# A change to a kernel

A Trainium2 kernel in raw Bass. Each change is traced through the code before it is run; then its result is given, and at the end why.

## The inputs

From the reference program:

~~~python
D_MODEL = 1024
BATCH = 1
SEQ = 256
DEPTH = 2
DEC_BATCH = 8
DEC_SEQ = 4
PAST_LEN = 256
PAGE_SIZE = 128
POOL_WIDTH = D_MODEL // 4
POOL_WINDOWS = (2, 4, 8, 16)
POOL_GROUPS = len(POOL_WINDOWS)
POOL_GROUP_WIDTH = POOL_WIDTH // POOL_GROUPS
POOL_BUF = max(POOL_WINDOWS) - 1
CONV_WIDTH = D_MODEL // 4
CONV_K = 31
CONV_BUF = CONV_K - 1
ATT_HEADS = 4
ATT_HEAD_DIM = D_MODEL // 8
ATT_WIDTH = ATT_HEADS * ATT_HEAD_DIM
ROT_DIM = ATT_HEAD_DIM // 4
ROPE_THETA = 500000.0
MOBA_BLOCK = 256
MOBA_TOPK = 3
MOBA_QUERY_ROWS = 128
MIX_WIDTH = POOL_WIDTH + CONV_WIDTH + ATT_WIDTH
IN_WIDTH = POOL_WIDTH + 2 * CONV_WIDTH + 3 * ATT_WIDTH
N_MEM = 256
MEM_HEADS = 4
MEM_HEAD_DIM = D_MODEL // MEM_HEADS
D_FF = ((8 * D_MODEL // 3 + 127) // 128) * 128
EPS = 1e-6
kernel_name = 'hybrid_pool_conv_moba_decoder_step'
~~~

The reference program's inputs, by name, type and shape:

~~~text
x_prompt: float32 [1, 256, 1024]
x_sample: float32 [8, 4, 1024]
cache_att_k: float32 [2, 20, 128, 4, 128]
cache_att_v: float32 [2, 20, 128, 4, 128]
cache_mem_k: float32 [2, 8, 256, 4, 256]
cache_mem_v: float32 [2, 8, 256, 4, 256]
state_pool: float32 [2, 8, 15, 256]
state_conv: float32 [2, 8, 30, 256]
page_table: int32 [8, 2]
mem_prompt: float32 [1, 256, 1024]
ln_ffn1: float32 [2, 1024]
w_ffn1_in: float32 [2, 1024, 5632]
w_ffn1_out: float32 [2, 2816, 1024]
ln_mix: float32 [2, 1024]
w_in: float32 [2, 1024, 2304]
pool_w: float32 [2, 4, 64, 64]
pool_scale: float32 [2, 256]
conv_dw_w: float32 [2, 31, 256]
conv_dw_b: float32 [2, 256]
conv_ln_g: float32 [2, 256]
conv_ln_b: float32 [2, 256]
conv_pw_w: float32 [2, 256, 256]
conv_pw_b: float32 [2, 256]
att_q_norm: float32 [2, 128]
att_k_norm: float32 [2, 128]
w_out: float32 [2, 1024, 1024]
ln_cross: float32 [2, 1024]
ln_mem: float32 [2, 1024]
w_cq: float32 [2, 1024, 1024]
w_ckv: float32 [2, 1024, 2048]
cq_norm: float32 [2, 256]
ck_norm: float32 [2, 256]
w_co: float32 [2, 1024, 1024]
ln_ffn2: float32 [2, 1024]
w_ffn2_in: float32 [2, 1024, 5632]
w_ffn2_out: float32 [2, 2816, 1024]
~~~

## The kernel

This version passes the check below. Parts that the changes do not touch are left out, as marked.

~~~python
from contextlib import ExitStack
import numpy as np
import concourse.bass as bass
from concourse import mybir
F32 = mybir.dt.float32
F32R = mybir.dt.float32r
I32 = mybir.dt.int32
ACT = mybir.ActivationFunctionType
ALU = mybir.AluOpType
AX = mybir.AxisListType
P = 128
D_MODEL, SEQ, DEPTH, SAMPLES, NEW, PAST, PAGE = 1024, 256, 2, 8, 4, 256, 128
TS = SAMPLES * NEW
T = SEQ + TS
KD = D_MODEL // P
D_FF = ((8 * D_MODEL // 3 + 127) // 128) * 128
KF = D_FF // P
POOL_W, CONV_W, HEADS, DH = 256, 256, 4, 128
ATT_W = HEADS * DH
WINDOWS = (2, 4, 8, 16)
PBUF, CONV_K = max(WINDOWS) - 1, 31
CBUF = CONV_K - 1
N_MEM, MDH = 256, 256
PAGES = PAST // PAGE
ROPE_DIM, THETA = DH // 4, 500000.0
EPS = 1e-6
MASKED = -1e30
PX = PBUF + SEQ + SAMPLES * (PBUF + NEW)
CX = CBUF + SEQ + SAMPLES * (CBUF + NEW)
ROWS = SAMPLES * HEADS * NEW
COLS = {}
# ... lines 32 to 35 left out
N_CONST = _at
PROWS = {}
# ... lines 38 to 43 left out
N_PROWS = _at
PARAMS_BY_POOL = ("conv_dw_w", "conv_dw_b", "conv_ln_g", "conv_ln_b", "conv_pw_b")
PARAMS_BY_ACT = tuple(_n for _n in PROWS if _n not in PARAMS_BY_POOL)
CX_ORDER = []
# ... lines 48 to 50 left out
MIX_ORDER = (["state_in"] + ["win"] * 6 + ["qk_stat", "win"] + ["qk_root"] * 4 + ["win"] + ["rope"] * 2 + ["att_k"] + ["rope"] * 2 + ["att_s", "att_k", "att_s"]
             + ["att_k"] * 2 + ["win"] + ["att_k"] * 2 + ["att_pt"] * 2 + ["att_k"] * 2 + ["tok"] * 3 + ["pool", "state_out"]
             + ["att_o"] * 2 + ["pw", "att_so"])
WIN_COLUMNS = (1, 2, 3, 4, 5, 6, 0, 7, 8)
UNITS, TURNS = {}, {}
# ... lines 56 to 65 left out
N_UNITS = _u
RING_UNITS = N_UNITS + N_UNITS % 2
N_TURNS = _t
assert N_TURNS % 2 == 0
ROPE_ORDER = (0, 2, 1, 3)
FIRST = 0
UNIT = 2048
OUT_PARTS = (8, 8, KF - 16)
def shape_constants():
    c = np.zeros((P, N_CONST), np.float32)
    def put(name, a):
        c[:a.shape[0], COLS[name][0]:COLS[name][0] + a.shape[1]] = a
# ... lines 78 to 86 left out
    inv, first = np.zeros((P, 2), np.float32), np.zeros((P, 2, max(WINDOWS)), np.float32)
    for g, win in enumerate(WINDOWS):
        rows = slice(64 * (g % 2), 64 * (g % 2) + 64)
# ... lines 90 to 101 left out
def trunk_kernel(nc, a, o):
    with ExitStack() as ctx:
        cursor = [nc.sbuf_base + (-nc.sbuf_base) % 64]
        def at(name, shape, dt, offset):
            return nc.alloc_sbuf_tensor_at(name, [P, *shape], dt, offset=offset)
        def region(n_elems):
            start = cursor[0]
            cursor[0] += 4 * n_elems
            cursor[0] += (-cursor[0]) % 32
            return start
        def sb(name, shape, dt=F32):
            return at(name, shape, dt, region(int(np.prod(shape))))
# ... lines 114 to 166 left out
        win_a = at("win_a", [PX], F32, kt_at + 8192)
        win_b = at("win_b", [PX], F32, kt_at + 8192 + 1696)
        win_c = at("win_c", [PX], F32, kt_at + 8192 + 2 * 1696)
# ... lines 170 to 177 left out
        def az(name, shape):
            start = zpos[0]
            zpos[0] += (4 * int(np.prod(shape)) + 31) // 32 * 32
            assert zpos[0] <= arena + 8 * KF * T, name
            return at(name, shape, F32, start)
# ... lines 183 to 187 left out
        pxt = az("pool_ext", [2, PX])
# ... lines 189 to 201 left out
        G = ctx.enter_context(nc.psum_tensor("pairs", [P, 2, 2, 512], F32))
        M = ctx.enter_context(nc.psum_tensor("fixed", [P, 4, 512], F32))
        SCORES, STAT, OUTS, NEWS = 0, 1, 2, 3
        def sem(name):
            return ctx.enter_context(nc.semaphore(name))
# ... lines 207 to 222 left out
        pooled, fresh_ready = sem("pooled"), sem("fresh_ready")
        kv_landed = [sem(f"kv_landed{i}") for i in range(4)]
        conv_new_done = sem("conv_new_done")
# ... lines 226 to 229 left out
        r_ready, pool_in, y_rounded = sem("r_ready"), sem("pool_in"), sem("y_rounded")
# ... lines 231 to 242 left out
        sp_passed, pool_passed, pe_passed = sem("sp_passed"), sem("pool_passed"), sem("pe_passed")
        x_sample_rows = mem_kt[0:TS, 1, 0:4, :].rearrange("p k c -> p (k c)")
        def cc(name, parts=P):
            return const[0:parts, COLS[name][0]:COLS[name][1]]
        ident = cc("ident")
        def par(L, name, k=0):
            r = PROWS[name][0] + k
            return prm_all[:, L, r:r + 1]
        def ap(t, offset, dims, parts=P, part0=0):
            full = t[part0:part0 + parts]
            return bass.AP(tensor=full.tensor, offset=full.offset + offset, ap=[[full.ap[0][0], parts], *dims])
        def into_row(h):
            at_h = COLS["pick"][0] + KD - 1 - h
            return const[:, at_h:at_h + KD]
        def from_row(h):
            return ap(const, COLS["ident"][0] + h, [[0, P]], KD)
        def conv_new(c):
            return cxt[:, c, CBUF + SEQ:].rearrange("p (b r) -> p b r", b=SAMPLES)
        sm = lambda i, n=1: small[:, i:i + n]
        eps = sm(0)
        def pool_diff(c):
            return pool_d[:, c, :]
        def diagonal(c):
            return ap(diag, c * SAMPLES * HEADS * TS, [[HEADS * TS + NEW, SAMPLES], [TS, HEADS], [1, NEW]])
        def spread_q(dve, att):
            for d in range(1 if att else 2):
                src = ap(z, (0 if att else d * T) + SEQ, [[NEW, SAMPLES], [T if att else 2 * T, HEADS], [1, NEW]])
                last = dve.tensor_copy(diagonal(d), src)
            last.then_inc(q_diag_ready, 1)
        def spread_p(dve):
            for c in range(2):
                ins = dve.tensor_copy(diagonal(c), M[:, SCORES, c * P:(c + 1) * P].rearrange("p (h b t) -> p b h t", h=HEADS, b=SAMPLES))
            return ins
        def head_rows(h):
            return slice(TS * h, TS * h + TS)
        def normalise_probs(dve, L, exp_sem, exp_value, tile, parts, done):
            dve.wait_ge(exp_sem, exp_value)
            dve.reciprocal(sm(48, 8), sm(24, 8))
            dve.drain()
            for h in range(HEADS):
                for c, s in enumerate(parts):
                    dve.tensor_scalar(tile[:, h, s], tile[:, h, s], sm(48 + 2 * h + c), None, ALU.mult).then_inc(done, 1)
        def raw_value(L, i, u):
            per_layer = RING_UNITS // 2 - (u % 2) * (RING_UNITS - N_UNITS)
            return 32 * (L * per_layer + i + u // 2 + 1)
        def half_value(L, i, u, half):
            return L * (2 * RING_UNITS) + i * 4 + (2 * u + half + 1)
        def half_inc(u, half):
            return 1 + (2 * (RING_UNITS - N_UNITS) if (u == N_UNITS - 1 and half) else 0)
        def turn_value(L, i, t):
            return L * N_TURNS + i * 2 + (t + 1)
        def passed(L, i, t):
            return turn_value(L, i, t) + 2
# ... lines 296 to 308 left out
        def chunks_of(u):
            for f in ("f1out", "f2out"):
                if UNITS[f] <= u < UNITS[f] + 12:
                    return OUT_PARTS[(u - UNITS[f]) % 3]
            return 8
        def kv_slot(n):
            return n % 2 + (2 if n >= SAMPLES and n % 4 >= 2 else 0)
        def by_act(mem, n):
            return not mem and (2 <= n < SAMPLES + 2 or n in (SAMPLES + 4, SAMPLES + 5))
        def kv_sem(mem, n):
            return act_landed[n % 2] if by_act(mem, n) else kv_landed[kv_slot(n)]
        def kv_value(L, mem, n):
            sizes = [(m, i, PAGES - (PAGES - 1) * m) for m in (False, True) for i in range(2 * SAMPLES) if kv_sem(m, i) is kv_sem(mem, n)]
            done = sum(size for m, i, size in sizes if (m, i) <= (mem, n))
            return L * (16 * sum(size for *_, size in sizes)) + 16 * done
        def page_numbers(eng, n):
            return [eng.value_load(pages[0:1, i:i + 1], min_val=0, max_val=a["cache_att_k"].shape[1] - 1)
                    for i in range((n % SAMPLES) * PAGES, (n % SAMPLES + 1) * PAGES)]
        def load_pages(eng, L, n, numbers):
            cache = a["cache_att_k"] if n < SAMPLES else a["cache_att_v"]
            tile = (att_v2 if kv_slot(n) >= 2 else att_kv)[:, n % 2]
            for c, which in enumerate(numbers):
                eng.dma_start(tile[:, c, :], cache[L, bass.ds(which, 1), :, :, :].rearrange("o p h d -> p (o h d)")
                              ).then_inc(kv_sem(False, n), 16)
        def load_params(eng, names, landed):
            for name in names:
                r, n = PROWS[name]
                src = a[name]
                if name == "conv_dw_w":
                    src = src.rearrange("l j (c p) -> (j c) l p", p=P)
                else:
                    src = src.rearrange("l (c p) -> c l p", p=P)
                eng.dma_start(param_rows[r:r + n, :, :], src).then_inc(landed, 16)
        block = ctx.enter_context(nc.Block())
        @block.sync
        def _(sp):
# ... lines 345 to 347 left out
            def load(L, i, u, src, nk=8, gates=False):
                sp.wait_ge(lo_ready, half_value(L, i, u, 1))
                sp.sem_inc(sp_passed, 1)
                dst = raw[:, u % 2, 0:nk * 256]
                if gates:
                    dst = dst.rearrange("p (k g c) -> p k g c", g=2, c=P)
                    for g in range(2):
                        sp.dma_start(dst[:, :, g, :], src[:, :, g, :]).then_inc(raw_landed[u % 2], 16)
                else:
                    sp.dma_start(dst.rearrange("p (k c) -> p k c", c=256), src).then_inc(raw_landed[u % 2], 32)
            def ffn_in(L, name, w):
                v = w.rearrange("l (k p) (g m c) -> l m p k g c", p=P, g=2, c=P)
                for j in range(2):
                    load(L, FIRST, UNITS[name] + j, v[L, j], gates=True)
                if L == 0 and name == "f1in":
                    sp.dma_start(const[:, P:], a["shape_constants"][:, P:]).then_inc(const_landed, 16)
                    sp.dma_start(rows_in[:, 1, :, :], a["mem_prompt"].rearrange("o (c p) d -> p (o c) d", p=P)).then_inc(mem_landed, 16)
                    sp.dma_start(pages[:, :], a["page_table"].rearrange("(o b) c -> o (b c)", o=1)).then_inc(pages_landed, 16)
                with sp.Fori(1, KF // 2) as i:
                    for j in range(2):
                        load(L, i, UNITS[name] + j, v[L, i * 2 + j], gates=True)
            def ffn_out(L, name, w):
                v = w.rearrange("l (k p) (m c) -> l m p k c", p=P, c=256)
                for m in range(4):
                    for n, nk in enumerate(OUT_PARTS):
                        load(L, 0, UNITS[name] + 3 * m + n, v[L, m, :, 8 * n:8 * n + nk, :], nk)
            def square(L, name, w, order):
                v = w.rearrange("l (k p) (m c) -> l m p k c", p=P, c=256)
                for n, m in enumerate(order):
                    load(L, 0, UNITS[name] + n, v[L, m])
# ... lines 378 to 387 left out
            for m in range(4):
                s = slice(2 * m * P, 2 * (m + 1) * P)
                sp.wait_ge(rows_ready, m + 1)
                sp.dma_start(o["y_prompt"].rearrange("o (c p) d -> p (o c) d", p=P)[:, :, s], y_rows[:, 0:2, s]).then_inc(final_landed, 16)
                sp.wait_ge(sample_rows_ready, m + 1)
                sp.dma_start(o["y_sample"].rearrange("b t d -> (b t) d")[:, s], y_rows[0:TS, 2, s]).then_inc(final_landed, 16)
            sp.wait_ge(final_landed, 128)
        @block.gpsimd
        def _(pool):
            pool.memset(ones[:, :], 1.0).then_inc(fills_done, 1)
            pool.memset(eps, EPS).then_inc(fills_done, 1)
            pool.memset(diag[:, :, :, :], 0.0).then_inc(fills_done, 1)
            pool.memset(pool_w[:, :, :], 0.0).then_inc(fills_done, 1)
            load_params(pool, PARAMS_BY_POOL, rows_landed)
            pool.dma_start(o["s_pool"][:, :, 0:PBUF - NEW, :], a["state_pool"][:, :, NEW:PBUF, :]).then_inc(carry_landed, 16)
            pool.dma_start(o["s_conv"][:, :, 0:CBUF - NEW, :], a["state_conv"][:, :, NEW:CBUF, :]).then_inc(carry_landed, 16)
            pool.wait_ge(pages_landed, 16)
            pool.wait_ge(fills_done, 4)
            pool.wait_ge(start_taken, 6)
            pool.wait_ge(const_landed, 16)
            def pooling(c):
                def add(out, a, b):
                    return pool.tensor_tensor(out, a, b, ALU.add)
                e = pxt[:, c, :]
                low, high = slice(0, 64), slice(64, P)
                inv = cc("inv_win")[:, c:c + 1]
                first = cc("inv_first").rearrange("p (c t) -> p c t", c=2)[:, c, :]
                w, w0 = slice(PBUF, PX), slice(PBUF, PBUF + max(WINDOWS))
                add(win_a[:, 1:], e[:, 1:], e[:, :-1])
                pool.drain()
                if c == 0:
                    sums = win_a, win_b
                    add(win_b[high, 3:], win_a[high, 3:], win_a[high, 1:-2])
                else:
                    sums = win_c, win_a
                    add(win_b[:, 3:], win_a[:, 3:], win_a[:, 1:-2])
                    pool.drain()
                    add(win_c[:, 7:], win_b[:, 7:], win_b[:, 3:-4])
                    pool.drain()
                    add(win_a[high, 15:], win_c[high, 15:], win_c[high, 7:-8])
                pool.drain()
                for g, s in zip(sums, (low, high)):
                    pool.tensor_scalar(pool_diff(c)[s, w], g[s, w], inv[s, :], None, ALU.mult)
                pool.drain()
                for g, s in zip(sums, (low, high)):
                    pool.tensor_tensor(pool_diff(c)[s, w0], g[s, w0], first[s, :], ALU.mult)
                pool.drain()
                ins = pool.tensor_tensor(pool_diff(c)[:, w], pool_diff(c)[:, w], e[:, w], ALU.subtract)
                pool.drain()
                return ins
            for L in range(DEPTH):
                pool.wait_ge(mixer_idle, L + 1)
                for g in range(4):
                    s = slice(64 * (g % 2), 64 * (g % 2) + 64)
                    pool.dma_start(pool_w[s, g // 2, s], a["pool_w"][L, g]).then_inc(mixer_params, 16)
                pool.dma_start(pw_w[:, :, :], a["conv_pw_w"][L].rearrange("(k p) c -> p k c", p=P)).then_inc(mixer_params, 16)
                pool.dma_start(ck_gain[:, :], a["ck_norm"][L].partition_broadcast(P)).then_inc(mixer_params, 16)
                pool.dma_start(pool_rows[0:120, :], a["state_pool"][L].rearrange("b r c -> (b r) c")).then_inc(states_in, 16)
                pool.dma_start(conv_rows[0:120, :, :], a["state_conv"][L].rearrange("(n b) r c -> (b r) n c", n=2)).then_inc(states_in, 16)
                for n in range(2):
                    load_pages(pool, L, n, page_numbers(pool, n))
                pool.wait_ge(pool_in, L + 1)
                pool.sem_inc(pool_passed, 1)
                for c in range(2):
                    pooling(c)
                pool.sem_inc(pooled, 1)
                for c in range(2):
                    windows = ap(cxt, c * CX + CBUF + SEQ, [[CBUF + NEW, SAMPLES], [1, NEW], [1, CONV_K]])
                    taps = ap(prm_all, L * N_PROWS + PROWS["conv_dw_w"][0] + c, [[0, SAMPLES], [0, NEW], [2, CONV_K]])
                    products = ap(tap_products, 0, [[NEW * CONV_K, SAMPLES], [CONV_K, NEW], [1, CONV_K]])
                    pool.tensor_tensor(products, windows, taps, ALU.mult)
                    pool.drain()
                    left = CONV_K
                    while left > 1:
                        half = (left + 1) // 2
                        first = ap(tap_products, 0, [[CONV_K, TS], [1, left - half]])
                        pool.tensor_tensor(first, first, ap(tap_products, half, [[CONV_K, TS], [1, left - half]]), ALU.add)
                        pool.drain()
                        left = half
                    pool.tensor_scalar(conv_acc[:, c, SEQ:T], ap(tap_products, 0, [[CONV_K, TS]]), par(L, "conv_dw_b", c), None, ALU.add)
                    pool.drain()
                pool.sem_inc(conv_new_done, 1)
                for b in (2, 3, 6, 7):
                    numbers = page_numbers(pool, b)
                    if b < 4:
                        pool.wait_ge(score_done, L * (2 * SAMPLES) + SAMPLES)
                    else:
                        pool.wait_ge(v_used, L * (2 * SAMPLES) + b - 4 + 1)
                    pool.sem_inc(pool_passed, 1)
                    load_pages(pool, L, SAMPLES + b, numbers)
                pool.wait_ge(acc_free, passed(L, 0, TURNS["state_out"][0]))
                for name, tile in (("att_k", k_tok), ("att_v", v_tok)):
                    pool.dma_start(o["p_" + name][L].rearrange("o (c p) h d -> p (o c) (h d)", p=P), tile[:, 0:2, :]).then_inc(out_landed, 16)
                    pool.dma_start(o["s_" + name][L].rearrange("b t h d -> (b t) (h d)"), tile[0:TS, 2, :]).then_inc(out_landed, 16)
                pool.dma_start(o["s_pool"][L][:, PBUF - NEW:PBUF, :], sstate[0:TS, 0:POOL_W]).then_inc(out_landed, 16)
                pool.dma_start(o["s_conv"][L][:, CBUF - NEW:CBUF, :], sstate[0:TS, POOL_W:]).then_inc(out_landed, 16)
                pool.dma_start(o["p_pool"][L, 0], pstate[0:PBUF, 0, :]).then_inc(out_landed, 16)
                pool.dma_start(o["p_conv"][L, 0], pstate[0:CBUF, 1, :]).then_inc(out_landed, 16)
                pool.wait_ge(out_landed, L * 160 + 128)
                pool.sem_inc(tiles_free, 1)
                pool.wait_ge(conv_silu, L + 1)
                for n in range(2 * SAMPLES):
# ... lines 490 to 496 left out
                    else:
                        pool.wait_ge(v_used, L * (2 * SAMPLES) + SAMPLES + b - 4 + 1)
                    pool.sem_inc(pool_passed, 1)
                    cache = a["cache_mem_k"] if b < 0 else a["cache_mem_v"]
                    tile = (mem_v2 if kv_slot(n) >= 2 else mem_kv)[:, n % 2]
# ... lines 502 to 506 left out
                pool.wait_ge(out_landed, L * 160 + 160)
                pool.sem_inc(tiles_free, 1)
            pool.wait_ge(carry_landed, 32)
        @block.scalar
        def _(act):
            def copy(out, in_):
                return act.activation(out, in_, ACT.Copy)
            def split(L, i, u, base=0):
                n = chunks_of(u) * 128
                act.wait_ge(raw_landed[u % 2], raw_value(L, i, u))
                kind, n_before = release(u)
                if kind == "turn":
                    act.wait_ge(acc_ready, passed(L, i, n_before))
                else:
                    act.wait_ge(unit_used, L * 16 + n_before + 1)
                for half in range(2):
                    s = slice(half * n, half * n + n)
                    copy(w_hi[:, u % 2, s], raw[:, u % 2, s]).then_inc(hi_ready, half_inc(u, half))
            NORMS = ("ln_ffn1", "ln_mix", "ln_cross", "ln_ffn2")
            def norm_in(L, n, m):
                if n == 0 and L == 0:
                    act.wait_ge(start_taken, 6)
                elif n == 0:
                    act.wait_ge(acc_free, passed(L - 1, 0, TURNS["f2out"][m]))
                else:
                    act.wait_ge(acc_free, passed(L, 0, TURNS[("", "f1out", "wout", "co")[n]][m]))
                for k in (2 * m, 2 * m + 1):
                    act.activation(h_hi[:, k, :], x[:, k, :], ACT.Copy, scale=par(L, NORMS[n], k)).then_inc(x_rounded, 1)
                act.activation(x_squares[:, 2 * m:2 * m + 2, :], x[:, 2 * m:2 * m + 2, :], ACT.Square).then_inc(sq_ready, 1)
            def norm_root(L, n):
                act.wait_ge(stat_ready, L * 4 + n + 1)
                act.activation(norm_r[:, :], M[:, STAT, 0:T], ACT.Sqrt, bias=eps, scale=1.0 / D_MODEL).then_inc(root_ready, 1)
            def ffn(L, first, fin, fout):
                u0 = UNITS[fin]
                def pair_in(i):
                    for j in range(2):
                        split(L, i, u0 + j + 1)
                        if i is FIRST and j == 0:
                            norm_root(L, 3 * first)
                        act.wait_ge(gate_scaled, L * (2 * KF) + i * 2 + (first * KF + j + 1))
                        act.activation(gate_up[:, 0, :], gate_up[:, 0, :], ACT.Silu).then_inc(silu_ready, 1)
                pair_in(FIRST)
# ... lines 549 to 564 left out
            def memory_squares():
                act.wait_ge(mem_landed, 16)
                for c in range(2):
                    act.activation(mem_squares[:, c, :], rows_in[:, 1, c, :], ACT.Square, accum_out=sm(1 + c))
                act.drain()
                act.activation(sm(3, 2), sm(1, 2), ACT.Sqrt, bias=eps, scale=1.0 / D_MODEL).then_inc(mem_sq, 1)
# ... lines 571 to 578 left out
                def key_half(L, t, n, out):
                    act.wait_ge(acc_ready, passed(L, 0, t))
                    copy(out, G[:, t % 2, 0, :]).then_inc(kt_half, 1)
# ... lines 582 to 595 left out
                def prompt_exp(h):
                    act.wait_ge(p_bias, L * 2 + 1)
                    for c, s in ((0, slice(0, 128)), (1, slice(128, 384))):
                        act.activation(probs[:, h, s], probs[:, h, s], ACT.Exp, bias=sm(16 + 2 * h + c), scale=DH ** -0.5,
                                       accum_out=sm(24 + 2 * h + c)).then_inc(p_exp, 1)
# ... lines 601 to 713 left out
        def _(dve):
            def tt(out, in0, in1, op):
                return dve.tensor_tensor(out, in0, in1, op)
            def stt(out, in0, scalar, in1, op0, op1):
                return dve.scalar_tensor_tensor(out, in0, scalar, in1, op0, op1)
            def split(L, i, u):
                n = chunks_of(u) * 128
                for half in range(2):
                    s = slice(half * n, half * n + n)
                    dve.wait_ge(hi_ready, half_value(L, i, u, half))
                    tt(w_lo[:, u % 2, s], raw[:, u % 2, s], w_hi[:, u % 2, s].bitcast(F32), ALU.subtract
                       ).then_inc(lo_ready, half_inc(u, half))
            def hi_lo(items, done, first_step=None):
                n = len(items)
                for k in range(n + 2):
# ... lines 729 to 738 left out
            NORMS = ("ln_ffn1", "ln_mix", "ln_cross", "ln_ffn2")
            def norm_in(L, n, m):
                for k in (2 * m, 2 * m + 1):
                    dve.wait_ge(x_rounded, L * 32 + 8 * n + k + 1)
                    stt(h_lo[:, k, :], x[:, k, :], par(L, NORMS[n], k), h_hi[:, k, :].bitcast(F32), ALU.mult, ALU.subtract).then_inc(h_ready, 1)
                if m > 0:
                    dve.wait_ge(sq_ready, L * 16 + 4 * n + m + 1)
                    ins = tt(x_squares[:, 0:2, :], x_squares[:, 0:2, :], x_squares[:, 2 * m:2 * m + 2, :], ALU.add)
                    if m == 3:
                        ins.then_inc(sq_summed, 1)
                    else:
                        dve.drain()
            def norm_root(L, n):
                dve.wait_ge(root_ready, L * 4 + n + 1)
                dve.reciprocal(norm_r[:, :], norm_r[:, :])
                dve.drain()
            def scaled(out, in_):
                return tt(out, in_, ap(norm_r, 0, [[0, 2], [1, T]]), ALU.mult)
            def free(ins):
                return ins.then_inc(acc_free, 1)
            def acc(L, t, i=0):
                dve.wait_ge(acc_ready, passed(L, i, t))
                return G[:, t % 2, :, :]
            def residual(L, t, m, scale):
                pair = acc(L, t)
                free(stt(x[:, 2 * m:2 * m + 2, :], pair[:, :, 0:T], scale, x[:, 2 * m:2 * m + 2, :], ALU.mult, ALU.add))
            def ffn(L, which, fin, fout):
                u0, t0 = UNITS[fin], TURNS[fin][0]
                def pair_in(i):
                    for j in range(2):
# ... lines 769 to 781 left out
                        dve.drain()
                        tt(lo, gate_up[:, 1, :], hi.bitcast(F32), ALU.subtract).then_inc(g_ready, 1)
                pair_in(FIRST)
                with dve.Fori(1, KF // 2) as i:
# ... lines 786 to 807 left out
            def memory_scaled():
                dve.wait_ge(mem_sq, 1)
                dve.reciprocal(sm(3, 2), sm(3, 2))
                dve.drain()
                for c in range(2):
                    dve.tensor_scalar(rows_in[:, 1, c, :], rows_in[:, 1, c, :], sm(3 + c), None, ALU.mult).then_inc(mem_norm, 1)
            def memory_taken():
                for n in range(4):
                    dve.wait_ge(mem_turned, n + 1)
                    dve.tensor_copy(mem_t[:, 2 * n:2 * n + 2, :], M[:, n, :].rearrange("p (k t) -> p k t", k=2)).then_inc(mem_taken, 1)
            def final_rows(m):
                dve.wait_ge(final_turned, m + 1)
                dve.tensor_copy(y_rows[:, 0:2, 2 * m * P:2 * (m + 1) * P], M[:, 2 * (m % 2), :].rearrange("p (c d) -> p c d", c=2)
                                ).then_inc(rows_ready, 1)
            dve.sem_inc(acc_free, 2)
            dve.sem_inc(lo_ready, 4)
            dve.sem_inc(mixer_idle, 1)
            for n in range(6):
                dve.wait_ge(start_turned, n + 1)
# ... lines 827 to 835 left out
            for L in range(DEPTH):
# ... lines 837 to 841 left out
                dve.wait_ge(const_landed, 16)
                dve.memset(pxt[:, :, 0:PBUF], 0.0)
                dve.memset(cxt[:, :, 0:CBUF], 0.0)
                def pool_new(c):
                    return pxt[:, c, PBUF + SEQ:].rearrange("p (b r) -> p b r", b=SAMPLES)
                pair = acc(L, TURNS["state_in"][0])
                for c in range(2):
                    for half in range(2):
                        dve.tensor_copy(conv_new(c)[:, 4 * half:4 * half + 4, 0:CBUF],
                                        pair[:, 0, 240 * c + 120 * half:240 * c + 120 * half + 120].rearrange("p (b r) -> p b r", b=4))
                    last = dve.tensor_copy(pool_new(c)[:, :, 0:PBUF], pair[:, 1, 120 * c:120 * c + 120].rearrange("p (b r) -> p b r", b=SAMPLES))
                free(last)
                def taps(j0, j1):
                    for j in range(j0, j1):
                        w = PROWS["conv_dw_w"][0] + 2 * j
                        for c in range(2):
                            out, src = conv_acc[:, c, 0:SEQ], cxt[:, c, j:j + SEQ]
                            if j == 0:
                                dve.tensor_scalar(out, src, prm_all[:, L, w + c:w + c + 1], par(L, "conv_dw_b", c), ALU.mult, ALU.add)
                            else:
                                stt(out, src, prm_all[:, L, w + c:w + c + 1], out, ALU.mult, ALU.add)
                        dve.drain()
                def win(n, j0=0, j1=0):
                    split(L, 0, UNITS["win"] + n + 1)
                    if n == 0:
                        norm_root(L, 1)
                    dve.drain()
                    taps(j0, j1)
                    if n == 8:
                        dve.wait_ge(acc_free, passed(L, 0, TURNS["win"][n] - 1))
                    return acc(L, TURNS["win"][n])
                free(scaled(conv_a[:, :, :], win(0)[:, :, 0:T]))
                free(scaled(conv_gate[:, :, :], win(1)[:, :, 0:T]))
                dve.drain()
                dve.sem_inc(gate_in, 1)
                free(scaled(z[:, 0:2, :], win(2)[:, :, 0:T]))
                dve.wait_ge(gate_ready, L + 1)
                tt(cxt[:, :, CBUF:CBUF + SEQ], conv_a[:, :, 0:SEQ], conv_gate[:, :, 0:SEQ], ALU.mult)
                tt(fresh[:, 2:4, :], conv_a[:, :, SEQ:T], conv_gate[:, :, SEQ:T], ALU.mult)
                dve.drain()
                for c in range(2):
                    last = dve.tensor_copy(conv_new(c)[:, :, CBUF:], fresh[:, 2 + c, :].rearrange("p (b t) -> p b t", b=SAMPLES))
                last.then_inc(fresh_ready, 1)
                for n in range(3, 6):
                    free(scaled(z[:, 2 * n - 4:2 * n - 2, :], win(n, 3 * n - 9, 3 * n - 6)[:, :, 0:T]))
                taps(9, 12)
                dve.wait_ge(rq_ready, L * 2 + 1)
                acc(L, TURNS["qk_stat"][0])
                dve.reciprocal(qk_rms[0:KD, :], qk_rms[0:KD, :]).then_inc(r_ready, 1)
                free(dve.drain())
                pair = win(6)
                tt(pxt[:, :, PBUF:PBUF + SEQ], pair[:, :, 0:SEQ], ap(norm_r, 0, [[0, 2], [1, SEQ]]), ALU.mult)
                free(tt(fresh[:, 0:2, :], pair[:, :, SEQ:T], ap(norm_r, SEQ, [[0, 2], [1, TS]]), ALU.mult))
                dve.drain()
                for c in range(2):
                    dve.tensor_copy(pool_new(c)[:, :, PBUF:], fresh[:, c, :].rearrange("p (b t) -> p b t", b=SAMPLES))
                dve.drain()
                dve.sem_inc(pool_in, 1)
                for j in range(4):
                    pair = acc(L, TURNS["qk_root"][j])
                    stt(z[:, 2 * j:2 * j + 2, :], z[:, 2 * j:2 * j + 2, :], par(L, "att_q_norm" if j < 2 else "att_k_norm"), pair[:, :, 0:T],
                        ALU.mult, ALU.mult).then_inc(z_normed, 1)
                    free(dve.drain())
                    if j < 3:
                        taps(12 + j, 13 + j)
                free(scaled(v_t[:, 0:2, :], win(7, 15, 19)[:, :, 0:T]))
                for place, j in enumerate(ROPE_ORDER):
                    if place == 2:
                        dve.wait_ge(acc_free, passed(L, 0, TURNS["att_k"][0]))
                        dve.sem_inc(dve_passed, 1)
                    pair = acc(L, TURNS["rope"][place])
                    turned = z[0:ROPE_DIM, 2 * j:2 * j + 2, :]
                    cos2 = ap(const, COLS["cos"][0], [[0, 2], [1, T]], ROPE_DIM)
                    sin2 = ap(const, COLS["sin"][0], [[0, 2], [1, T]], ROPE_DIM)
                    free(tt(rope_tmp[0:ROPE_DIM, :, :], pair[0:ROPE_DIM, :, 0:T], sin2, ALU.mult))
                    tt(turned, turned, cos2, ALU.mult)
                    dve.drain()
                    tt(turned, turned, rope_tmp[0:ROPE_DIM, :, :], ALU.add).then_inc(z_done, 1)
                    dve.drain()
                spread_q(dve, att=True)
                for j in range(2):
                    if j == 1:
                        dve.wait_ge(acc_free, passed(L, 0, TURNS["att_k"][1]))
                        dve.sem_inc(dve_passed, 1)
                    pair = acc(L, TURNS["att_s"][j])
                    blocks = pair.rearrange("p e (n c) -> p e n c", n=2)[:, :, :, 0:P]
                    causal4 = ap(const, COLS["causal"][0], [[0, 2], [0, 2], [1, P]])
                    out = ap(probs, 2 * j * 384, [[384, 2], [256, 2], [1, P]])
                    tt(out, blocks, causal4, ALU.add)
                    free(dve.tensor_copy(probs[:, 2 * j:2 * j + 2, P:2 * P], pair[:, :, P:2 * P]))
                dve.drain()
                peak = small[:, 72:80].rearrange("p (h c) -> p h c", c=2)
                dve.tensor_reduce(peak[:, :, 0], probs[:, :, 0:P], AX.X, ALU.max, negate=True)
                dve.tensor_reduce(peak[:, :, 1], probs[:, :, P:384], AX.X, ALU.max, negate=True)
                dve.drain()
                dve.tensor_scalar(sm(16, 8), sm(72, 8), DH ** -0.5, None, ALU.mult).then_inc(p_bias, 2)
                taps(19, 27)
                free(scaled(v_t[:, 2:4, :], win(8)[:, :, 0:T]))
                normalise_probs(dve, L, p_exp, L * 16 + 8, probs, (slice(0, P), slice(P, 384)), p_probs)
                dve.wait_ge(acc_free, passed(L, 0, TURNS["att_k"][5]))
                dve.sem_inc(dve_passed, 1)
                for j in range(2):
                    pair = acc(L, TURNS["att_pt"][j])
                    free(dve.tensor_copy(probs_t[:, 2 * j:2 * j + 2, :], pair[:, :, 0:384]))
                taps(27, CONV_K)
                dve.sem_inc(conv_done, 1)
                dve.wait_ge(news_done, L + 1)
                dve.wait_ge(score_done, L * (2 * SAMPLES) + SAMPLES)
                dve.tensor_copy(sprobs[:, 0:PAST], M[:, SCORES, 0:PAST])
                tt(sprobs[:, PAST:], M[:, NEWS, 0:TS], cc("own"), ALU.add)
                dve.drain()
                dve.tensor_reduce(sm(64), sprobs[:, :], AX.X, ALU.max, negate=True)
                dve.drain()
                dve.tensor_scalar(sm(5), sm(64), DH ** -0.5, None, ALU.mult).then_inc(s_bias, 1)
                dve.wait_ge(acc_free, passed(L, 0, TURNS["att_k"][SAMPLES - 1]))
                dve.sem_inc(dve_passed, 1)
                for c in range(3):
                    n = P if c < 2 else TS
                    pair = acc(L, TURNS["tok"][c])
                    dve.tensor_copy(k_tok[0:n, c, :], pair[0:n, 0, :])
                    last = dve.tensor_copy(v_tok[0:n, c, :], pair[0:n, 1, :])
                    free(last)
                    if c == 0:
                        dve.wait_ge(s_exp, L * 2 + 1)
                        dve.reciprocal(sm(7), sm(6))
                        dve.drain()
                        dve.tensor_scalar(sprobs[:, :], sprobs[:, :], sm(7), None, ALU.mult).then_inc(s_probs, 1)
                dve.wait_ge(ln_sum, L + 1)
                for c in range(2):
                    last = stt(conv_acc[:, c, :], M[:, STAT, 0:T], -1.0 / CONV_W, conv_acc[:, c, :], ALU.mult, ALU.add)
                last.then_inc(ln_centred, 1)
                dve.wait_ge(s_turned, L * 2 + 1)
# ... lines 974 to 977 left out
                for c in range(2):
                    last = stt(y_lo[:, c, :], pair[:, c, 0:T], par(L, "pool_scale", c), y_hi[:, c, :].bitcast(F32), ALU.mult, ALU.subtract
                               ).then_inc(y_ready, 1)
                free(dve.drain())
                pair = acc(L, TURNS["state_out"][0])
                dve.tensor_copy(sstate[0:TS, :], pair[0:TS, 0, :])
                dve.tensor_copy(pstate[0:PBUF, 0, :], pair[0:PBUF, 1, 0:256])
                free(dve.tensor_copy(pstate[0:CBUF, 1, :], pair[0:CBUF, 1, 256:512]))
                dve.wait_ge(ln_root, L + 1)
                dve.reciprocal(norm_r[:, :], norm_r[:, :])
                dve.drain()
                for c in range(2):
                    last = stt(conv_acc[:, c, :], conv_acc[:, c, :], par(L, "conv_ln_g", c), norm_r[:, :], ALU.mult, ALU.mult)
                last.then_inc(ln_out, 1)
                for j in range(2):
                    pair = acc(L, TURNS["att_o"][j])
                    s = slice(4 + 2 * j, 6 + 2 * j)
                    dve.tensor_copy(y_hi[:, s, 0:SEQ], pair[:, :, 0:SEQ])
                    dve.drain()
                    free(tt(y_lo[:, s, 0:SEQ], pair[:, :, 0:SEQ], y_hi[:, s, 0:SEQ].bitcast(F32), ALU.subtract))
                pair = acc(L, TURNS["pw"][0])
                dve.wait_ge(y_rounded, L * 4 + 4)
# ... lines 1000 to 1008 left out
                dve.drain()
                tt(lo, new, hi.bitcast(F32), ALU.subtract).then_inc(y_ready, 1)
                free(dve.drain())
                for n in range(4):
# ... lines 1013 to 1029 left out
                def ckv_out(n):
                    pair = acc(L, TURNS["ckv"][n])
                    if n < HEADS:
                        dve.wait_ge(mk_sq, L * 8 + 2 * n + 2)
                        free(dve.tensor_copy(mk[:, :, n * MDH:(n + 1) * MDH], pair[:, :, 0:MDH]))
                    else:
                        free(dve.tensor_copy(mv[:, :, (n - HEADS) * MDH:(n - HEADS + 1) * MDH], pair[:, :, 0:MDH]))
# ... lines 1037 to 1066 left out
                for c in range(2):
                    for h in range(HEADS):
                        s = slice(h * MDH, (h + 1) * MDH)
                        stt(mk[:, c, s], mk[:, c, s], sm(56 + 4 * c + h), ck_gain[:, :], ALU.mult, ALU.mult).then_inc(mk_ready, 1)
                ckv_out(4)
                dve.wait_ge(score_done, L * 16 + 2 * SAMPLES)
                dve.tensor_reduce(sm(64), M[:, SCORES, 0:N_MEM], AX.X, ALU.max, negate=True)
                dve.drain()
                dve.tensor_scalar(sm(5), sm(64), MDH ** -0.5, None, ALU.mult).then_inc(s_bias, 1)
                dve.wait_ge(s_exp, L * 2 + 2)
                dve.reciprocal(sm(7), sm(6))
                dve.drain()
                dve.tensor_scalar(cx_sprobs[:, :], cx_sprobs[:, :], sm(7), None, ALU.mult).then_inc(s_probs, 1)
                split(L, 0, UNITS["ckv"] + 6)
                ckv_out(5)
# ... lines 1082 to 1089 left out
                for j in range(2):
# ... lines 1091 to 1093 left out
                    dve.drain()
                    dve.tensor_scalar(sm(16 + 4 * j, 4), sm(72 + 4 * j, 4), MDH ** -0.5, None, ALU.mult).then_inc(cx_bias, 1)
                for j in range(2):
                    dve.wait_ge(p_exp, L * 16 + 8 + 4 * j + 4)
                    free(dve.reciprocal(sm(48 + 4 * j, 4), sm(24 + 4 * j, 4)))
                dve.drain()
                for h in range(HEADS):
                    for c in range(2):
                        s = slice(256 * c, 256 * c + 256)
                        dve.tensor_scalar(cx_probs[:, h, s], cx_probs[:, h, s], sm(48 + 2 * h + c), None, ALU.mult).then_inc(p_probs, 1)
                split(L, 0, UNITS["co"])
                ckv_out(7)
# ... lines 1106 to 1131 left out
        def _(pe):
            def mm(out, lhsT, rhs, start=True, stop=True, **kw):
                return pe.matmul(out, lhsT, rhs, start=start, stop=stop, **kw)
            def take(L, t, i=0):
                pe.wait_ge(acc_free, turn_value(L, i, t))
                return G[:, t % 2, :, :]
            def unit(L, i, u, pair, rhs, first=True, last=True, nk=8, k0=0, tokens=T, wait=None):
                for k in range(nk):
                    if k % (nk // 2) == 0:
                        pe.wait_ge(lo_ready, half_value(L, i, u, k // (nk // 2)) + 4)
                    if wait is not None:
                        wait(k0 + k)
                    r_hi, r_lo = rhs(k0 + k)
# ... lines 1145 to 1151 left out
            def norm(L, n):
                pe.wait_ge(sq_summed, L * 4 + n + 1)
                for k in range(2):
                    ins = mm(M[:, STAT, 0:T], ones[:, :], x_squares[:, k, :], k == 0, k == 1)
                ins.then_inc(stat_ready, 1)
            def h(k):
                return h_hi[:, k, :], h_lo[:, k, :]
            def h_wait(L, n):
                return lambda k: pe.wait_ge(h_ready, L * 32 + 8 * n + k + 1)
            def ffn(L, which, n, fin, fout):
                def pair_in(i):
                    for j in range(2):
                        pair = take(L, TURNS[fin][j], i)
                        unit(L, i, UNITS[fin] + j, pair, h, wait=h_wait(L, n))
                        if i is FIRST and j == 0:
                            norm(L, n)
# ... lines 1168 to 1170 left out
                for m in range(4):
                    pair = take(L, TURNS[fout][m])
                    for q, nk in enumerate(OUT_PARTS):
                        unit(L, 0, UNITS[fout] + 3 * m + q, pair, lambda k: (g_hi[:, k, :], g_lo[:, k, :]),
                                   q == 0, q == 2, nk, 8 * q,
                                   wait=(lambda k: pe.wait_ge(g_ready, L * (2 * KF) + which * KF + k + 1)) if m == 0 else None)
                        if q == 0 and m > 0 and fout == "f2out" and L + 1 == DEPTH:
                            final_turn(L, m - 1)
# ... lines 1179 to 1182 left out
            def turn(out, in_, n=P):
                return pe.transpose(out, in_, ident[0:n, 0:n])
            def memory_turn():
                pe.wait_ge(mem_norm, 2)
                for n in range(4):
                    for e in range(2):
                        for c in range(2):
                            ins = turn(M[:, n, 256 * e + P * c:256 * e + P * c + P], rows_in[:, 1, c, (2 * n + e) * P:(2 * n + e + 1) * P])
                    ins.then_inc(mem_turned, 1)
            def final_turn(L, m):
                pe.wait_ge(acc_free, passed(L, 0, TURNS["f2out"][m]))
                if m > 1:
                    pe.wait_ge(rows_ready, m - 1)
                    pe.wait_ge(sample_rows_ready, m - 1)
                for c in range(3):
                    n = P if c < 2 else TS
                    for e in range(2):
                        at_e = (c % 2) * 2 * P + e * P
                        ins = turn(M[0:n, 2 * (m % 2) + c // 2, at_e:at_e + P], x[:, 2 * m + e, c * P:c * P + n])
                ins.then_inc(final_turned, 1)
# ... lines 1203 to 1224 left out
            for L in range(DEPTH):
# ... lines 1226 to 1234 left out
                def win(n):
                    pair = take(L, TURNS["win"][n])
                    unit(L, 0, UNITS["win"] + n, pair, h, wait=h_wait(L, 1))
                    if n == 0:
                        norm(L, 1)
                def att_scores(b):
                    pe.wait_ge(kt_whole, L * SAMPLES + b + 1)
                    for hd in range(HEADS):
                        ins = mm(M[head_rows(hd), SCORES, 0:PAST], diag[:, 0, b * HEADS + hd, :], att_kt[:, b % 2, hd, :],
                                 b == 0, b == SAMPLES - 1, skip_group_check=True)
                    ins.then_inc(score_done, 1)
                def att_turned(b):
                    pair = take(L, TURNS["att_k"][b])
                    pe.wait_ge(kv_sem(False, b), kv_value(L, False, b))
                    for hd in range(HEADS):
                        for c in range(PAGES):
                            col = 256 * (hd % 2) + P * c
                            ins = turn(pair[:, hd // 2, col:col + P], att_kv[:, b % 2, c, hd * P:(hd + 1) * P])
                    ins.then_inc(acc_ready, 1)
                def att_keys(b):
                    att_scores(b)
                    att_turned(b + 2)
# ... lines 1257 to 1320 left out
                pe.wait_ge(conv_done, L + 1)
                pe.wait_ge(conv_new_done, L + 1)
                for c in range(2):
                    ins = mm(M[:, STAT, 0:T], ones[:, :], conv_acc[:, c, :], c == 0, c == 1)
# ... lines 1325 to 1329 left out
                pair = take(L, TURNS["pool"][0])
                pe.wait_ge(pooled, L + 1)
                pe.wait_ge(mixer_params, L * 96 + 96)
                for c in range(2):
# ... lines 1334 to 1338 left out
                pair = take(L, TURNS["state_out"][0])
                pe.wait_ge(fresh_ready, L + 1)
                for k in range(4):
                    turn(pair[0:TS, 0, k * P:(k + 1) * P], fresh[:, k, :])
# ... lines 1343 to 1355 left out
                def att_values(b):
                    n = SAMPLES + b
                    tile = att_v2 if b % 4 >= 2 else att_kv
                    pe.wait_ge(kv_sem(False, n), kv_value(L, False, n))
                    for c in range(PAGES):
                        for hd in range(HEADS):
                            ins = mm(M[head_rows(hd), OUTS, 0:DH], diag[:, c, b * HEADS + hd, :], tile[:, b % 2, c, hd * DH:(hd + 1) * DH],
                                     False, b == SAMPLES - 1 and c == PAGES - 1, skip_group_check=True)
                    ins.then_inc(v_used, 1)
# ... lines 1365 to 1387 left out
                def y(k):
                    return y_hi[:, k, :], y_lo[:, k, :]
# ... lines 1390 to 1412 left out
                def mem_keys(b):
                    pe.wait_ge(kv_sem(True, b), kv_value(L, True, b))
                    for half in range(2):
                        pair = take(L, TURNS["mem_k"][2 * b + half])
                        for q in range(4):
                            for c in range(2):
                                hd = 4 * half + q
                                col = 256 * (q % 2) + P * c
                                ins = turn(pair[:, q // 2, col:col + P], mem_kv[:, b % 2, c, hd * P:(hd + 1) * P])
                        ins.then_inc(acc_ready, 1)
                def mem_scores(b):
                    pe.wait_ge(acc_free, passed(L, 0, TURNS["mem_k"][2 * b + 1]))
                    for d in range(2):
                        for hd in range(HEADS):
                            ins = mm(M[head_rows(hd), SCORES, 0:N_MEM], diag[:, d, b * HEADS + hd, :], mem_kt[:, b % 2, 2 * hd + d, :],
                                     b == 0 and d == 0, b == SAMPLES - 1 and d == 1, skip_group_check=True)
                    ins.then_inc(score_done, 1)
                def mem_values(b):
                    n = SAMPLES + b
                    tile = mem_v2 if b % 4 >= 2 else mem_kv
                    pe.wait_ge(kv_sem(True, n), kv_value(L, True, n))
                    for c in range(2):
                        for hd in range(HEADS):
                            ins = mm(M[head_rows(hd), OUTS, 0:MDH], diag[:, c, b * HEADS + hd, :], tile[:, b % 2, c, hd * MDH:(hd + 1) * MDH],
                                     b == 0 and c == 0, b == SAMPLES - 1 and c == 1, skip_group_check=True)
                    ins.then_inc(v_used, 1)
# ... lines 1439 to 1527 left out
_OUTS = {
# ... lines 1529 to 1535 left out
def kernel(**inputs):
# ... lines 1537 to 1543 left out
    ins = {key[3:]: nc.dram_tensor(key, a.shape, _mybir.dt.from_np(a.dtype), kind="ExternalInput").ap() for key, a in arrays.items()}
    outs = {name: nc.dram_tensor(f"out_{name}", shape, _mybir.dt.float32, kind="ExternalOutput").ap() for name, shape in _OUTS.items()}
# ... lines 1546 to 1549 left out
~~~

## The check

Each version is built for the chip and then run in the instruction-level simulator with its race detector on. The run must end, and the outputs must be finite and agree with the reference within bounds. A version can fail by a data race, a semaphore race, a deadlock, NaN or inf, wrong values, a read of memory that it has not written, or a refusal by the build. The simulator fills memory that was never written with NaN and refuses most reads of bytes that still belong to an earlier tile.

## Change 1, to the kernel above

~~~diff
--- before.py
+++ after.py
@@ -405,36 +405,6 @@
             pool.wait_ge(fills_done, 4)
             pool.wait_ge(start_taken, 6)
             pool.wait_ge(const_landed, 16)
-            def pooling(c):
-                def add(out, a, b):
-                    return pool.tensor_tensor(out, a, b, ALU.add)
-                e = pxt[:, c, :]
-                low, high = slice(0, 64), slice(64, P)
-                inv = cc("inv_win")[:, c:c + 1]
-                first = cc("inv_first").rearrange("p (c t) -> p c t", c=2)[:, c, :]
-                w, w0 = slice(PBUF, PX), slice(PBUF, PBUF + max(WINDOWS))
-                add(win_a[:, 1:], e[:, 1:], e[:, :-1])
-                pool.drain()
-                if c == 0:
-                    sums = win_a, win_b
-                    add(win_b[high, 3:], win_a[high, 3:], win_a[high, 1:-2])
-                else:
-                    sums = win_c, win_a
-                    add(win_b[:, 3:], win_a[:, 3:], win_a[:, 1:-2])
-                    pool.drain()
-                    add(win_c[:, 7:], win_b[:, 7:], win_b[:, 3:-4])
-                    pool.drain()
-                    add(win_a[high, 15:], win_c[high, 15:], win_c[high, 7:-8])
-                pool.drain()
-                for g, s in zip(sums, (low, high)):
-                    pool.tensor_scalar(pool_diff(c)[s, w], g[s, w], inv[s, :], None, ALU.mult)
-                pool.drain()
-                for g, s in zip(sums, (low, high)):
-                    pool.tensor_tensor(pool_diff(c)[s, w0], g[s, w0], first[s, :], ALU.mult)
-                pool.drain()
-                ins = pool.tensor_tensor(pool_diff(c)[:, w], pool_diff(c)[:, w], e[:, w], ALU.subtract)
-                pool.drain()
-                return ins
             for L in range(DEPTH):
                 pool.wait_ge(mixer_idle, L + 1)
                 for g in range(4):
@@ -446,11 +416,7 @@
                 pool.dma_start(conv_rows[0:120, :, :], a["state_conv"][L].rearrange("(n b) r c -> (b r) n c", n=2)).then_inc(states_in, 16)
                 for n in range(2):
                     load_pages(pool, L, n, page_numbers(pool, n))
-                pool.wait_ge(pool_in, L + 1)
-                pool.sem_inc(pool_passed, 1)
-                for c in range(2):
-                    pooling(c)
-                pool.sem_inc(pooled, 1)
+                pool.wait_ge(fresh_ready, L + 1)
                 for c in range(2):
                     windows = ap(cxt, c * CX + CBUF + SEQ, [[CBUF + NEW, SAMPLES], [1, NEW], [1, CONV_K]])
                     taps = ap(prm_all, L * N_PROWS + PROWS["conv_dw_w"][0] + c, [[0, SAMPLES], [0, NEW], [2, CONV_K]])
@@ -861,6 +827,34 @@
                             else:
                                 stt(out, src, prm_all[:, L, w + c:w + c + 1], out, ALU.mult, ALU.add)
                         dve.drain()
+                def pooling(c):
+                    e = pxt[:, c, :]
+                    low, high = slice(0, 64), slice(64, P)
+                    inv = cc("inv_win")[:, c:c + 1]
+                    first = cc("inv_first").rearrange("p (c t) -> p c t", c=2)[:, c, :]
+                    w, w0 = slice(PBUF, PX), slice(PBUF, PBUF + max(WINDOWS))
+                    tt(win_a[:, 1:], e[:, 1:], e[:, :-1], ALU.add)
+                    dve.drain()
+                    if c == 0:
+                        sums = win_a, win_b
+                        tt(win_b[high, 3:], win_a[high, 3:], win_a[high, 1:-2], ALU.add)
+                    else:
+                        sums = win_c, win_a
+                        tt(win_b[:, 3:], win_a[:, 3:], win_a[:, 1:-2], ALU.add)
+                        dve.drain()
+                        tt(win_c[:, 7:], win_b[:, 7:], win_b[:, 3:-4], ALU.add)
+                        dve.drain()
+                        tt(win_a[high, 15:], win_c[high, 15:], win_c[high, 7:-8], ALU.add)
+                    dve.drain()
+                    for g, rows in zip(sums, (low, high)):
+                        stt(pool_diff(c)[rows, w], g[rows, w], inv[rows, :], e[rows, w], ALU.mult, ALU.subtract)
+                    dve.drain()
+                    for g, rows in zip(sums, (low, high)):
+                        tt(g[rows, w0], g[rows, w0], first[rows, :], ALU.mult)
+                    dve.drain()
+                    for g, rows in zip(sums, (low, high)):
+                        ins = tt(pool_diff(c)[rows, w0], g[rows, w0], e[rows, w0], ALU.subtract)
+                    return ins
                 def win(n, j0=0, j1=0):
                     split(L, 0, UNITS["win"] + n + 1)
                     if n == 0:
@@ -896,7 +890,6 @@
                 for c in range(2):
                     dve.tensor_copy(pool_new(c)[:, :, PBUF:], fresh[:, c, :].rearrange("p (b t) -> p b t", b=SAMPLES))
                 dve.drain()
-                dve.sem_inc(pool_in, 1)
                 for j in range(4):
                     pair = acc(L, TURNS["qk_root"][j])
                     stt(z[:, 2 * j:2 * j + 2, :], z[:, 2 * j:2 * j + 2, :], par(L, "att_q_norm" if j < 2 else "att_k_norm"), pair[:, :, 0:T],
@@ -935,15 +928,18 @@
                 dve.tensor_reduce(peak[:, :, 1], probs[:, :, P:384], AX.X, ALU.max, negate=True)
                 dve.drain()
                 dve.tensor_scalar(sm(16, 8), sm(72, 8), DH ** -0.5, None, ALU.mult).then_inc(p_bias, 2)
-                taps(19, 27)
+                taps(19, 23)
                 free(scaled(v_t[:, 2:4, :], win(8)[:, :, 0:T]))
                 normalise_probs(dve, L, p_exp, L * 16 + 8, probs, (slice(0, P), slice(P, 384)), p_probs)
+                dve.wait_ge(conv_new_done, L + 1)
+                pooling(0)
                 dve.wait_ge(acc_free, passed(L, 0, TURNS["att_k"][5]))
                 dve.sem_inc(dve_passed, 1)
                 for j in range(2):
                     pair = acc(L, TURNS["att_pt"][j])
                     free(dve.tensor_copy(probs_t[:, 2 * j:2 * j + 2, :], pair[:, :, 0:384]))
-                taps(27, CONV_K)
+                pooling(1).then_inc(pooled, 1)
+                taps(23, CONV_K)
                 dve.sem_inc(conv_done, 1)
                 dve.wait_ge(news_done, L + 1)
                 dve.wait_ge(score_done, L * (2 * SAMPLES) + SAMPLES)
~~~

### Trace

1. The diff, hunk by hunk.
- Hunk 1 removes `pooling` from GpSimd: writes of `win_a`, `win_b`, `win_c`, `pool_d`, reads of `pxt`, `const`.
- Hunk 2 drops `wait_ge(pool_in, L + 1)`, one `pool_passed` increment, both `pooling` calls and `sem_inc(pooled, 1)`; it adds `pool.wait_ge(fresh_ready, L + 1)` before the sample convolution.
- Hunk 3 adds `pooling` on VectorE, fusing multiply and subtract in `stt` and scaling `g[rows, w0]` in place.
- Hunk 4 drops `dve.sem_inc(pool_in, 1)`.
- Hunk 5 splits the taps as 19..23 and 23..31, adds `wait_ge(conv_new_done, L + 1)`, and places `pooling(0)` and `pooling(1).then_inc(pooled, 1)` around the `att_pt` copies.

2. Are the values unchanged? PX = 15 + 256 + 8·19 = 423 elements, 1692 bytes, within the 1696 spacing. `w` is 15:423, `w0` is 15:31.
- c = 0: low uses `win_a` (window 2, written from column 1), high uses `win_b` (window 4, from column 3).
- c = 1: low uses `win_c` (window 8, from 7), high uses `win_a` (window 16, from 15).
- `stt` gives g·inv − e over `w`; columns 15:31 then get g·first − e, as before.
- The in-place scaling of `win_a[low, w0]` is erased when `pooling(1)` rewrites `win_a[:, 1:]`.
Every read column has a writer, and the arithmetic matches.

3. Are the operands legal? All are fp32 in SBUF. The Trainium skill, "VectorE: DVE Perf Modes", says the compiler refuses an instruction whose SBUF inputs, pointer scalar included, start on different partitions. Here `g`, `inv`, `e` and `first` all carry `[rows, ...]`, starting together at 0 or 64. No refusal and no cross-quadrant pair.

4. Do the taps cover the kernel? 0..9 in `win(3..5)`, 9..12, 12..15, 15..19 in `win(7)`, 19..23, 23..31: each of 31 once.

5. Waits removed from GpSimd. `pool_in` ordered these three things, among others.
- `pxt`: now written and read on VectorE, with `dve.drain()` after the `pool_new` copies.
- `cxt` sample windows: history columns `0:CBUF` are copied before the drain in `win(0)`, new columns before `last.then_inc(fresh_ready, 1)`, with a drain ahead of that pair. The c = 0 copy carries no increment, but it precedes `last` on a strict FIFO queue, the same arrangement TensorE relies on with `fresh_ready`. Values are 1 for L = 0, 2 for L = 1.
- `tap_products` and `conv_acc[:, c, SEQ:T]` are now written earlier in VectorE's stream. `conv_acc` sample columns 256:288 are disjoint from the 0:256 that `taps` writes. The allocation of `tap_products` is left out, so overlaps with it cannot be traced.
`pool_passed` has no waiter in the printed lines.

6. Does the new `conv_new_done` wait close a cycle? GpSimd needs `mixer_idle`, `fresh_ready` and its page loads, all before this point of VectorE's stream. The increment follows `pool.drain()`, once per layer, so L + 1 is reached. No cycle.

7. `pooled` and its consumer. TensorE waits `pooled >= L + 1` before reading `pool_d`. The increment rides on the last high-half subtract of c = 1. All c = 0 writes and the `stt` writes are behind drains; the low-half subtract precedes it in FIFO order. VectorE reaches it after the `att_pt` turns, which come before `pool` in `MIX_ORDER`, so no cycle arises.

8. Neighbours on VectorE. The last instructions of `pooling(0)` read `win_a[low, 15:31]` and `win_b[high, 15:31]` with no drain after them. Then come a wait, `sem_inc(dve_passed, 1)`, two copies carrying `acc_free` increments, and `pooling(1)` writes `win_a[:, 1:]`. Is that write after read ordered? `acc` waits on `acc_ready`, which does not certify those reads by itself in the printed lines. The Trainium skill, "PSUM — Partial Sum Buffer", states VectorE's queue is strict FIFO; two datapath copies lie between read and write. A detector might still ask for a drain; this is a possible fault, not a certain one.

9. When are the window buffers written, and who else owns those bytes? `win_a = at("win_a", [PX], F32, kt_at + 8192)`, with `win_b` and `win_c` up to kt_at + 8192 + 5084. These are placed by hand inside the region named `kt_at`, not taken from `region`. The attention keys `att_kt[:, b % 2, hd, :]` hold 2 × 4 × 256 fp32 = 8192 bytes, which is exactly the offset, if `att_kt` starts at `kt_at`. `mem_kt[:, b % 2, 2 * hd + d, :]` is 2 × 8 × 256 × 4 = 16384 bytes, so the windows fit its second slot. That slot is filled in the cross-attention phase (`mem_k` turns) and by `x_sample_rows` at start. `start_taken >= 6` covers the latter, and VectorE's pooling is long after it. The previous layer's `mem_scores` reads finish before `score_done` and the later turns VectorE waits on. On these counts, moving pooling into the `att_k` phase does not touch `att_kt`. The allocation lines 114 to 166 and 170 to 177 are left out.

10. When is `pool_d` written now? Formerly right after `win(6)`, now after `win(8)` and `normalise_probs`, and `pxt` must live until after `att_pt`. `pxt = az("pool_ext", [2, PX])` comes from a bump allocator in the arena and is read again by the `state_out` turn region later, so its bytes are plausibly its own. The placement of `pool_d` is left out. The added `wait_ge(conv_new_done, L + 1)` stands directly before `pooling(0)`, and nothing in `pooling` reads `conv_acc`. Its only use there is to order `pooling` writes after GpSimd's accesses to `tap_products` (32 × 31 × 4 = 3968 bytes). In the old code GpSimd ran pooling first, then the products, in program order with drains. If `tap_products` shares bytes with the windows, the new order is products, then `pooling`, and this wait orders it.

11. If instead it shared with `pool_d`, the old code would have overwritten `pool_d` before TensorE's read, and the old code passes, so that overlap is excluded. For L = 1, GpSimd's product writes follow `fresh_ready >= 2`, incremented by VectorE after layer 0's pooling and many drains. That direction is ordered too.

12. `sem_inc(conv_done, 1)` follows `taps(23, 31)`, whose last step ends in `dve.drain()`. TensorE still waits on both `conv_done` and `conv_new_done`. `taps` touches only `conv_acc`, `cxt`, `prm_all`, none written by the undrained tail of `pooling(1)`. GpSimd's later waits (`score_done`, `v_used`, `acc_free`) are unchanged.

13. Weighing. Values, operands, semaphore counts and wait cycles close on printed lines. No fault is certain. The possible ones rank: first the undrained write after read of `win_a` in step 8, held by FIFO order with two copies between; second an earlier GpSimd write of `tap_products` or `conv_acc` sample columns onto bytes whose sharing is not printed. The riskiest new cross-engine access is VectorE's write of the windows in the `kt_at` region, closed by `dve.wait_ge(conv_new_done, L + 1)` and the 8192 offset. The forecast is a pass, with a data race as the main alternative.

Verdict before the run: it passes the check (chance of passing: 57 in 100).

### Result

The version failed with a data race.

~~~text
RaceCondition: Single-core race (core 0)
WRITE(win_a_96) without proper synchronization with prior op READ(win_a_96) which is DVE instruction #328, but this WRITE is only synchronized with DVE instructions through #327.
Prior Instruction I-3540 : DVE TensorTensor out=[dt.float32@pool_diff_111_set+15:[[846, 64], [1, 16]]] in=[dt.float32@win_a_96_set+15:[[423, 64], [1, 16]], dt.float32@pool_ext_109_set+15:[[846, 64], [1, 16]]] op=AluOpType.subtract 
Current Instruction I-3548 : DVE TensorTensor out=[dt.float32@win_a_96_set+1:[[423, 128], [1, 422]]] in=[dt.float32@pool_ext_109_set+424:[[846, 128], [1, 422]], dt.float32@pool_ext_109_set+423:[[846, 128], [1, 422]]] op=AluOpType.add 
~~~

## Trying a fix

Step 8 found this fault. Its undrained read is I-3540, DVE #328, the c = 0 low-half subtract at win_a+15. Its later write is I-3548, the c = 1 first add at win_a+1, synchronized only through #327. FIFO order did not satisfy the detector; a drain between the two calls must.

~~~diff
--- before.py
+++ after.py
@@ -934,4 +934,5 @@
                 dve.wait_ge(conv_new_done, L + 1)
                 pooling(0)
+                dve.drain()
                 dve.wait_ge(acc_free, passed(L, 0, TURNS["att_k"][5]))
                 dve.sem_inc(dve_passed, 1)
~~~

The drain completes both closing subtracts of pooling(0), so #328 and the high-half read lie behind it when pooling(1) rewrites win_a and win_b. It changes no semaphore count and adds no wait on another engine. After pooling(1), the first tap step drains before anything printed reuses the windows. The remaining risk is a second race, such as the earlier tap_products writes or later reuse of the kt_at region, whose allocations are left out. A pass is likely. Chance of passing: 82 in 100.

The patched version passed the check.

The pass confirms that the missing drain was the only fault the check met here; the patched version was not run on a chip. It cures the race. The drain makes VectorE finish both subtracts before its `acc_free` wait. A drain before `return ins` would serve too, and so would a wait on an increment carried by the subtract, so "must" holds for ordering, not for a drain alone.

## Why change 1 failed

The message gives the rule for VectorE: a write must be synchronized with an earlier read of the same bytes even on one engine, and queue order does not count. The last `dve.drain()` before the read precedes the subtract loop, and the `probs_t` copies add none. Before the change, `pool.drain()` before `return ins` closed each call. The Trainium skill, "PSUM — Partial Sum Buffer", calls VectorE's queue strict FIFO and says a drain waits for the engine to go idle; the checker asks for more than FIFO.

The trace in hindsight. Step 8 named the exact pair, then set it aside: "A detector might still ask for a drain; this is a possible fault, not a certain one." Step 13 repeated it as "held by FIFO order with two copies between". Both let queue order and intervening instructions stand in for synchronization. No printed wait in that stretch names an increment carried by the subtract or a later VectorE instruction.

The diff showed the loss: the removed block ends in `pool.drain()` before `return ins`, the added block does not. Step 5 listed only what `pool_in` ordered and missed that drain.

Steps 5 and 7 also lean on FIFO, but there another engine waits on a later instruction's increment; the patched version, unchanged there, drew no report. Step 5's comparison, "the same arrangement TensorE relies on with `fresh_ready`", is not borne out by the printed lines: after that wait TensorE reads `fresh`, whose conv half was written before a drain, not the undrained `conv_new` copies. The pass also clears the second possible fault of step 13, the unseen sharing of `tap_products` or `conv_acc` bytes, in the simulator only.

To carry over. When a helper that reuses scratch buffers is rewritten or moved to another engine, compare its drains one for one with the old body, and check that a drain, or a semaphore wait that covers those reads, lies between one call's last reads and the next call's first write of the same buffer. This race detector does not take VectorE queue order alone as ordering that pair.
